# A change to a kernel

A Trainium2 kernel in raw Bass. Each change is traced through the code before it is run; then its result is given, and at the end why.

## The inputs

From the reference program:

~~~python
D_MODEL = 1024
BATCH = 1
SEQ = 256
DEPTH = 1
D_MIX = D_MODEL
RWKV_WIDTH = D_MIX // 2
RWKV_HEAD_DIM = 64
RWKV_HEADS = RWKV_WIDTH // RWKV_HEAD_DIM
DECAY_LORA = 64
ICLR_LORA = 64
GATE_LORA = 128
GLA_V_WIDTH = D_MIX - RWKV_WIDTH
GLA_HEADS = 4
GLA_DV = GLA_V_WIDTH // GLA_HEADS
GLA_DK = GLA_DV // 2
GLA_K_WIDTH = GLA_HEADS * GLA_DK
GLA_GATE_LORA = 16
GLA_TAU = 16.0
GLA_CHUNK = 16
N_GROUPS = 4
EXPERTS_PER_GROUP = 8
N_EXPERTS = N_GROUPS * EXPERTS_PER_GROUP
TOP_K = 2
D_EXPERT = 512
MOE_BLOCK = 128
RMS_EPS = 1e-6
RWKV_GN_EPS = 64e-5
RWKV_SPLITS = (RWKV_WIDTH, RWKV_WIDTH, RWKV_WIDTH, DECAY_LORA, DECAY_LORA, ICLR_LORA, ICLR_LORA, GATE_LORA)
GLA_SPLITS = (GLA_K_WIDTH, GLA_K_WIDTH, GLA_V_WIDTH, GLA_GATE_LORA, GLA_GATE_LORA, GLA_V_WIDTH)
RWKV_COLS = sum(RWKV_SPLITS)
D_IN_PROJ = RWKV_COLS + sum(GLA_SPLITS)
DEPTH_2 = 2
N_EVEN = (DEPTH_2 + 1) // 2
N_ODD = DEPTH_2 // 2
Q_BLOCK = 128
EPS = 1e-6
SB_HEADS = 8
SB_HEAD_DIM = 64
MLA_HEADS = 8
def setup_inputs(seed=0):
    out = dict(first_inputs(seed))
    for name, value in second_inputs(seed + 1).items():
        if name != "x":
            out[name + "_2"] = value
    return out
def setup_inputs(seed=0):
    import zlib
    import numpy as np
    out = dict(_drawn_inputs(seed))
    spreads = {}
    factors = {'rw_ln_b': 4.122,
     'moe_b_coarse': 3.5,
     'moe_b_fine': 3.016,
     'att_q_latent_norm_2': 5.425,
     'att_kv_latent_norm_2': 3.754,
     'att_q_norm_2': 3.385,
     'att_k_norm_2': 4.162,
     'ssm_norm_2': 42.958,
     'ssm_a_re_2': 200.0,
     'dffn_norm_2': 5.68,
     'moe_norm_2': 4.348,
     'ssm_a_im_2': 2.9,
     'ssm_log_dt_2': 2.913,
     'ssm_b_re_2': 2.863,
     'ssm_b_im_2': 3.255,
     'ssm_c_re_2': 2.995,
     'ssm_c_im_2': 2.827}
    for name, (base, spread) in spreads.items():
        noise = np.random.default_rng([zlib.crc32(name.encode()), seed]).standard_normal(out[name].shape)
        drawn = base * np.exp(spread * noise) if base else spread * noise
        out[name] = jnp.asarray(drawn.astype(out[name].dtype))
    for name, factor in factors.items():
        out[name] = (out[name] * factor).astype(out[name].dtype)
    return out
~~~

## The kernel

This version passes the check below. Parts that the changes do not touch are left out, as marked.

~~~python
from contextlib import ExitStack
import numpy as np
import concourse.bass as bass
from concourse import mybir
F32 = mybir.dt.float32
ALU = mybir.AluOpType
ACT = mybir.ActivationFunctionType
AXX = mybir.AxisListType.X
P = 128
T = 256
TT = T // P
D = 1024
KT = D // P
# ... lines 14 to 16 left out
NH = 8
HP = NH // 2
# ... lines 19 to 21 left out
DIRS = 2
W = NH * HD
EXPM = float(np.exp(np.float32(-0.5)))
EPS = 1e-6
# ... lines 26 to 35 left out
N_E1, F1 = 32, 512
N_E2, F2 = 8, 3584
FC = 512
NFC = F2 // FC
CAP = P
HALF = CAP // 2
QUART = CAP // 4
THIRDS = 3 * QUART
ROOM = (CAP, THIRDS, THIRDS) + (HALF,) * 5
# ... lines 45 to 99 left out
NCONST = _n
class Ring:
    def __init__(self, banks, filled, emptied, stages):
        self.banks, self.filled, self.emptied = banks, filled, emptied
        self.at, n = {}, 0
# ... lines 105 to 110 left out
    def claim(self, pe, n):
        if n >= len(self.banks):
            pe.wait_ge(self.emptied, n - len(self.banks) + 1)
        return self.bank(n)
    def claim_two(self, pe, n, after=-1):
        pe.wait_ge(self.emptied, max(n - len(self.banks) + 2, after + 1))
        return self.bank(n), self.bank(n + 1)
    def take(self, eng, n):
        eng.wait_ge(self.filled, n + 1)
        return self.bank(n)
    def landed(self, eng, n):
        eng.wait_ge(self.emptied, n + 1)
class Own:
    def __init__(self, eng, sem):
        self.eng, self.sem, self.n = eng, sem, 0
# ... lines 126 to 132 left out
def block_kernel(nc, a, out):
    ctx = ExitStack()
    with ctx:
        def sb(name, shape, dt=F32, stack=None):
            return (stack or ctx).enter_context(nc.sbuf_tensor(name, shape, dt))
        def sem(name):
            return ctx.enter_context(nc.semaphore(name))
        par = sb("par", [P, NPAR])
        rows = sb("rows", [P, NROW])
        con = sb("con", [P, NCONST])
        x_sb = sb("x_sb", [P, TT, D])
        xn = sb("xn", [P, TT, D])
        hT = sb("hT", [P, KT, T])
        st = sb("st", [P, 96])
        wr = sb("wr", [P, KT, 48])
        slot = [sb(f"slot{i}", [P, KT, FC]) for i in range(3)]
# ... lines 149 to 162 left out
        ident = cst("ident")
        low = ctx.enter_context(nc.psum_tensor("low", [P, 4, 512], F32))
        high = ctx.enter_context(nc.psum_tensor("high", [P, 4, 512], F32))
        psum = [low[:, i, :] for i in range(4)] + [high[:, i, :] for i in range(4)]
# ... lines 167 to 174 stand in the diff
        gc = sb("gc", [P, DIRS, 2, T], stack=gla)
        gce = sb("gce", [P, DIRS, 2, T], stack=gla)
        gP = sb("gP", [P, DIRS, 3, 2 * T], stack=gla)
        gPc = sb("gPc", [P, DIRS, 2 * NCH], stack=gla)
# ... lines 179 to 198 left out
        S = sb("S", [P, NCH, 4, HD], stack=rw)
# ... lines 200 to 204 left out
        a2 = sb("a2", [P, W], stack=rw)
# ... lines 206 to 211 left out
        bon = sb("bon", [P, TT, NH], stack=rw)
# ... lines 213 to 215 left out
        flat1 = slot[1][:].rearrange("p a b -> p (a b)")
# ... lines 217 to 220 left out
        flat0, flat2, flath = [x[:].rearrange("p a b -> p (a b)") for x in (slot[0], slot[2], hT)]
# ... lines 222 to 225 left out
        gate_ = pT[:, 4:8, :].rearrange("p a b -> p (a b)").rearrange("p (t w) -> p t w", t=TT)
# ... lines 227 to 236 left out
        att = ExitStack()
        sqkT = sb("sqkT", [P, 8, T], stack=att)
        sV = sb("sV", [P, TT, W], stack=att)
        lat = sb("lat", [P, TT, 416], stack=att)
# ... lines 241 to 246 left out
        qhT = sb("qhT", [MQK, NH, T], stack=att)
        khT = sb("khT", [MQK, NH, T], stack=att)
        rp = sb("rp", [P, 3, NH * MR // 2], stack=att)
        sqr = sb("sqr", [P, NH * MQK], stack=att)
        stt = sb("stt", [P, 8, NH], stack=att)
        flat_q = wq_up[:, :, :].rearrange("p a b -> p (a b)")
        pair_of = lambda x: x[:, 0:6 * P].rearrange("p (h c) -> p h c", h=2)
        sz = [pair_of(flat0[:, hp * 6 * P:hp * 6 * P + 6 * P]) for hp in range(HP)]
        soft_ = [pair_of(flat1[:, hp * 6 * P:hp * 6 * P + 6 * P]) for hp in range(HP)]
        fail = [pair_of(wkv_up[:, :]), pair_of(flat_q)]
        mz = [pair_of(xn[:, 0, :]), pair_of(flat_q[:, 6 * P:12 * P])]
        mp = [pair_of(xn[:, 1, :]), pair_of(kh[:, :, :, :].rearrange("p t h c -> p (t h c)"))]
        pTt = [pair_of(lat[:, :, :].rearrange("p a b -> p (a b)")), pair_of(flat1)]
        norms = [st[:, 32:48], flat0[:, 24 * P:24 * P + 16]]
        att.close()
        ssm = ExitStack()
        uT = sb("uT", [P, 4, STEP, NSTEP], stack=ssm)
        par16 = sb("par16", [P, 24, 16], stack=ssm)
# ... lines 265 to 298 left out
        ffn = ExitStack()
# ... lines 300 to 316 left out
        yacc = sb("yacc", [CAP, D], stack=ffn)
# ... lines 318 to 324 stand in the diff
        xT1 = flat3(xgT).rearrange("p (k t) -> p k t", k=KT)
        def down_tile(i, f):
            if i == 8:
                return flath[:, f * D:f * D + D] if f < 2 else ninth[f - 1]
            return slot[i][:, 2 * f:2 * f + 2, :].rearrange("p a b -> p (a b)")
        gq, uq = hact_[0:QUART, 0:FC], hact_[0:QUART, FC:2 * FC]
        part = hact_[0:2 * QUART, 2 * FC:4 * FC].rearrange("p (a b) -> p a b", a=2)
        hq = sg[:, :, :].rearrange("p a b -> p (a b)")[0:QUART, :]
        ffn.close()
# ... lines 334 to 340 stand in the diff
        router_in = sem("router_in")
        slot_in = [sem(f"slot_in{i}") for i in range(9)]
        v_filled, v_emptied = sem("v_filled"), sem("v_emptied")
        s_filled, s_emptied = sem("s_filled"), sem("s_emptied")
        dve_own, act_own = sem("dve_own"), sem("act_own")
# ... lines 346 to 379 left out
        stick_filled, stick_emptied = sem("stick_filled"), sem("stick_emptied")
# ... lines 381 to 396 left out
        gu_read = sem("gu_read")
        down_read = sem("down_read")
# ... lines 399 to 413 left out
        V = Ring(psum[0:4], v_filled, v_emptied, [
            ("ln1", 4), ("gl_z", 2)]
            + [(f"gl{d}_{n}", 2) for d in range(DIRS) for n in ("q", "h")] + [(f"gl{d}_{n}", 2) for n in ("own", "y") for d in range(DIRS)]
            + [("kk", 2)]
            + [(f"rw{d}_{n}", c) for d in range(DIRS) for n, c in (("l", 8), ("inv", inv_len), ("g", 2), ("r", 2), ("o", 2), ("s", 1), ("ya", 2), ("s1", 1), ("y", 2))]
            + [("mixT", 2), ("ln2", 3), ("route1", 1), ("ln2c", 1), ("route1b", 1), ("rank1", 1), ("count1", 1),
# ... lines 420 to 428 left out
        SOLVE_S = (("T3", 2), ("T4", 2), ("v0", 2), ("T5", 2), ("T6", 2), ("v1", 2), ("tam", 4), ("h", 2))
        SQK = (0, 2, 1, 3)
        S_ = Ring(psum[4:8], s_filled, s_emptied, [
# ... lines 432 to 438 stand in the diff
            + [("ffn", 7 * (NFC - 1)), ("ffn_last", 4 + 2), ("lag", 4), ("s5in", 16), ("glu", 4)])
# ... lines 440 to 494 left out
        def weight_load(e, j):
# ... lines 496 to 502 stand in the diff
            for j in range(3):
                use(f"f{u}_{j}", 2 if j == 2 else 3 * (u % 2) + j)
# ... lines 505 to 509 left out
        class Mixed:
            def __init__(self):
# ... lines 512 to 514 left out
                self.up_sum, self.y_half = sem("mixed_up_sum"), sem("mixed_y_half")
# ... lines 516 to 527 left out
                stages = []
# ... lines 529 to 561 left out
        class Quads:
            def __init__(self):
                self.filled, self.emptied = sem("quads_filled"), sem("quads_emptied")
                self.sel_ready, self.sel_weighted = sem("quads_sel_ready"), sem("quads_sel_weighted")
                self.hid_copied, self.y_copied = sem("quads_hid_copied"), sem("quads_y_copied")
                self.gate_sum, self.silu = sem("quads_gate_sum"), sem("quads_silu")
                self.hid_ready, self.y_half = sem("quads_hid_ready"), sem("quads_y_half")
                self.groups = N_E1 // 4
                stages = [(("x", 0), 2)]
                for e in range(N_E1):
# ... lines 572 to 576 left out
                    if j == 1:
                        stages.append((("selT", g), 1))
                    if j == 2 and g + 1 < self.groups:
# ... lines 580 to 590 stand in the diff
        RW_ORDER = (6, 2, 3, 0, 1, 4, 5, 7)
        def rw_item(i):
            return S_.at["rw_k"] + i if i < 3 else S_.at["rw_rest"] + i - 3
        def either(eng, x, inline, dense, packed, gathered=None):
# ... lines 595 to 602 left out
            eng.wait_ge(route_known, 1 if x is moe1 else 2)
# ... lines 604 to 620 left out
        ROOTS = by_tile_("ln1") + ["gla", "kk"] + by_tile_("gn", "ln2", "halves") + ["lat", "heads"] + \
# ... lines 622 to 625 left out
        def _(sp):
            def load(name, src, ring=None, item=None):
                if isinstance(ring, Ring):
                    sp.wait_ge(ring.filled, item + 1)
                elif ring is not None:
# ... lines 631 to 639 stand in the diff
            load("g1", win(1))
            sp.dma_start(con[:, P:NCONST], a["con"][:, P:NCONST]).then_inc(tables_in, 16)
# ... lines 642 to 648 left out
            sp.dma_start(a2[:], a["a2"]).then_inc(lora_in, 16)
# ... lines 650 to 662 left out
            sp.wait_ge(v_filled, V.at["rw0_y"] + 2)
            weight(1, 2, d1)
            sp.wait_ge(s_filled, S_.at["rw1_h"] + 2)
            weight(0, 1, u1)
            sp.wait_ge(v_filled, V.at["rw1_o"] + 2)
            weight(1, 0, g1)
            weight(1, 1, u1)
            sp.wait_ge(v_filled, V.at["rw1_y"] + 2)
# ... lines 671 to 678 left out
            sp.dma_start(ninth[0], last[:, 0:2 * D]).then_inc(slot_in[8], 16)
            for f in (2, 3):
                sp.dma_start(ninth[f - 1], last[:, f * D:f * D + D]).then_inc(slot_in[8], 16)
            for e in range(2, N_E1):
                if e < N_E1 - 1:
                    sp.wait_ge(gate_read, e - 1)
                    weight(e, 0, g1)
                    sp.wait_ge(gu_read, e - 1)
# ... lines 687 to 698 stand in the diff
            fg, fu, fd = a["dffn_w_gate_2"], a["dffn_w_up_2"], a["dffn_w_down_2"]
            def whole(name, src, ready=None, value=None):
                if ready is not None:
# ... lines 702 to 710 stand in the diff
            sp.dma_start(bL[:, 0], a["bT"]).then_inc(ssm_in, 16)
            sp.dma_start(bN, a["bN"]).then_inc(ssm_in, 16)
            whole("f1_0", fg[1])
# ... lines 714 to 725 left out
            sp.wait_ge(s_filled, S_.at["glu"] + 4)
# ... lines 727 to 731 left out
            for n in range(UNITS + 1):
                if n < UNITS:
# ... lines 734 to 741 left out
                    if n >= 2:
                        sp.wait_ge(gu_read, N_E1 + NFC + n - 1)
                    sp.dma_start(flat_slot(s + 1), u2_[chunk(n), :, :].rearrange("o p n -> (o p) n")
                                 ).then_inc(slot_in[s + 1], 16)
                if n:
                    s = 3 * ((n - 1) % 2) + 2
                    if n >= 3:
                        sp.wait_ge(down_read, N_E1 + NFC + n - 2)
# ... lines 750 to 752 left out
            for j in range(4):
                t, c = j // 2, j % 2
                sp.wait_ge(out_ready, j + 1)
                sp.dma_start(parts[:, t, c, :], x_sb[:, t, c * 512:c * 512 + 512]).then_inc(out_done, 16)
            sp.wait_ge(out_done, 64)
        @block.tensor
        def _(pe):
            def mm(o, l, r, start=True, stop=True):
                return nc.tensor.matmul(o, l, r, start=start, stop=stop)
# ... lines 762 to 772 left out
            def turned(name, t=TT - 1):
                V.landed(pe, tile_item(name, t, 1))
# ... lines 775 to 791 left out
            def project_T(o, w, c, width=P, x=hT):
                for k in range(KT):
                    last = mm(o, w[:, k, c:c + width], x[:, k, :], k == 0, k == KT - 1)
                return last
            def project(o, w, t, c, n, late=None):
                for k in range(KT):
                    if late is not None and k >= 4:
# ... lines 799 to 809 stand in the diff
                for k in range(2):
                    last = project_T(b[:, k * T:k * T + T], w, (2 * j + k) * P)
# ... lines 812 to 957 left out
            def solved(d, fill):
# ... lines 959 to 997 left out
                for l in range(2, NLEV + 1):
                    for t in range(TT):
                        if l == 2:
                            pe.wait_ge(inv_start, 2 * d + t + 1)
                        by_rows(base + inv_at["w", l, t], t, LA, X, base + inv_at["x", l - 1, t] + 1 if l > 2 else -1)
# ... lines 1003 to 1012 stand in the diff
                        if l < NLEV:
                            by_heads(base + inv_at["x", l, t], t, w_landed)
                        else:
                            V.landed(pe, w_landed)
                            b = V.bank(base + inv_at["xt", l, t])
                            for j in range(NH):
                                for e in half:
                                    last = mm(b[e, j * 64:j * 64 + 64], WM[e, t, 4 * (j % 2) + j // 2, :], XT[e, t, j, :])
# ... lines 1021 to 1026 stand in the diff
                    two = S_.claim_two(pe, S_.at[f"rw{d}_tam"] + 2 * t)
# ... lines 1028 to 1078 left out
            def gates():
                pe.wait_ge(gate_in, 16)
                pe.wait_ge(lora_act, 2)
                for t in range(TT):
                    b = S_.claim(pe, S_.at["rw1_gate"] + t)
                    mm(b[:, :], pT[:, 14, t * P:t * P + P], g2[:, :]).then_inc(S_.filled, 1)
            def other_half():
                for j in range(2):
                    b = S_.claim(pe, S_.at["rw1_mixg"] + j)
                    for k in range(2):
                        for t in range(TT):
                            c = W + (2 * j + k) * P
                            last = nc.tensor.transpose(b[:, k * T + t * P:k * T + t * P + P], xn[:, t, c:c + P], ident)
                    last.then_inc(S_.filled, 1)
            def bonus():
                pe.wait_ge(rk_ready, 1)
                b = S_.claim(pe, S_.at["rw1_bonus"])
                for t in range(TT):
                    for k in range(4):
                        last = mm(b[:, t * NH + 2 * k:t * NH + 2 * k + 2], kds[:, k, t * P:t * P + P],
                                  headk[:, k, :])
                last.then_inc(S_.filled, 1)
# ... lines 1101 to 1143 left out
            pe.wait_ge(rw_turned, 1)
# ... lines 1145 to 1153 stand in the diff
            for t in range(TT):
# ... lines 1155 to 1184 left out
            def expert_hidden(parity, loaded, hid, vn, blocks, at=None, x=hT):
                vf, ve, vp = hid
                i = 3 * parity if at is None else at
                gate, up = slot[i:i + 2]
                pe.wait_ge(slot_in[i], 16 * loaded[0])
                pe.wait_ge(slot_in[i + 1], 16 * loaded[1])
                for f in blocks:
# ... lines 1192 to 1194 left out
                    project_T(b[:, T:2 * T], up, f * P, P, x).then_inc(vf, 1)
# ... lines 1196 to 1214 left out
            def dense(x):
# ... lines 1216 to 1223 left out
                hid, out_ = (x.hid_filled, x.hid_emptied, 0), (x.out_filled, x.out_emptied, 0)
                pairs = x.count * x.nfc // 2
                whole = pairs - 1 if x is moe1 else pairs
# ... lines 1227 to 1252 left out
                def turn_hidden(n, bank, up_item):
                    pe.wait_ge(x.x_emptied, up_item + 1)
                    o = psum[bank % 4]
                    for f in range(4):
                        last = nc.tensor.transpose(o[:, f * CAP:f * CAP + CAP], hsb[:, f * P:f * P + P], ident)
                    last.then_inc(x.x_filled, 1)
                def down_proj(n, c, parity, arrived_, before, at=None):
                    j = 2 + (3 * parity if at is None else at)
                    pe.wait_ge(slot_in[j], 16 * arrived_)
                    pe.wait_ge(x.x_emptied, n + 1)
                    if c == 0 and before is not None:
                        pe.wait_ge(x.y_emptied, 2 * before + 2)
                    for h in range(2):
                        for f in range(4):
                            last = mm(psum[4 + h][:, :], hTs[:, f, :], down_tile(j, f)[:, h * 512:h * 512 + 512],
                                      c == 0 and f == 0, c == x.nfc - 1 and f == 3)
                        if c == x.nfc - 1:
                            last.then_inc(x.y_filled, 1)
                    if c < x.nfc - 1:
                        last.then_inc(down_read, 1)
# ... lines 1273 to 1338 left out
            def packed(x):
# ... lines 1340 to 1391 left out
                def turn_hidden(n):
                    ring.landed(pe, ring.at["hid", n])
                    o = ring.claim(pe, ring.at["hT", n])
                    w = ROOM[m.seq[n][0]]
                    for f in range(4):
                        last = nc.tensor.transpose(o[:, f * w:f * w + w], hsb[0:w, f * P:f * P + P], ident[0:w, 0:w])
                    last.then_inc(ring.filled, 1)
                def down_proj(n):
# ... lines 1400 to 1437 left out
                    if c < NFC - 1:
                        last.then_inc(down_read, 1)
# ... lines 1440 to 1478 left out
            def quads(x):
# ... lines 1480 to 1496 left out
                def turn_hidden(e, n):
                    pe.wait_ge(m.hid_ready, n)
                    o = ring.claim(pe, ring.at["hT", e])
                    for f in range(4):
                        last = nc.tensor.transpose(o[:, f * QUART:f * QUART + QUART], hq[:, f * P:f * P + P],
                                                   ident[0:QUART, 0:QUART])
                    last.then_inc(ring.filled, 1)
                def down_proj(e):
                    w = weights(e, 2)
                    ring.landed(pe, ring.at["hT", e])
                    o = ring.claim(pe, ring.at["y", e])
# ... lines 1508 to 1520 stand in the diff
                    pe.wait_ge(m.sel_weighted, g + 1)
# ... lines 1522 to 1525 left out
                for e in range(N_E1 - 2):
# ... lines 1527 to 1532 left out
                    if j == 2 and g + 1 < m.groups:
                        gather_quad(g + 1)
                    if e == N_E1 - 3:
# ... lines 1536 to 1547 stand in the diff
            def gather_quad(g):
# ... lines 1549 to 1571 left out
            def experts(x, rank_item, count_item, *sparse):
# ... lines 1573 to 1582 left out
                def rank_second():
                    mm(b[:, n:2 * n], cst("before"), msk[:, 1, 0:n], False, True).then_inc(V.filled, 1)
# ... lines 1585 to 1594 left out
                pe.wait_ge(normed, TT * NORMS.index("ln2" if x is moe1 else "moe") + TT)
# ... lines 1596 to 1610 left out
            keep_busy(V.claim(pe, tile_item("att", 0)), 5)
# ... lines 1612 to 1764 left out
                def product(i, left, right):
                    b = S_.claim(pe, n + i)
                    for k in range(2):
                        last = mm(b[:, :], left[:, k, :], right[:, k, :], k == 0, k == 1)
                    last.then_inc(S_.filled, 1)
# ... lines 1770 to 1880 left out
        def _(act):
            own = Own(act, act_own)
            def f(o, i, func, bias=0.0, scale=1.0, **k):
                return nc.scalar.activation(o, i, func, bias=bias, scale=scale, **k)
            def root(name, o, i):
                act.wait_ge(meansq, ROOTS.index(name) + 1)
                f(o, i, ACT.Sqrt).then_inc(rooted, 1)
            def empty(n, *moves):
                b = S_.take(act, n)
                for o, pick, scale in moves:
# ... lines 1891 to 1902 stand in the diff
            own.settle()
# ... lines 1904 to 1921 left out
            for t in range(TT):
                b = S_.take(act, S_.at["gl_og"] + t)
                f(ogs[:, t, :], b[:, :], ACT.Silu).then_inc(S_.emptied, 1)
# ... lines 1925 to 1970 left out
            for d in range(DIRS):
                for t in range(TT):
# ... lines 1973 to 1975 left out
                    empty(n + 2, (BKt[:, t, 1, :], whole, 1.0))
                if d == 0:
                    for t in range(TT):
# ... lines 1979 to 1997 stand in the diff
                        v = (l - 4) // 2
                        for r in range(2):
# ... lines 2000 to 2005 stand in the diff
                    for e in range(2):
                        empty(S_.at[f"rw{d}_tam"] + 2 * t + e,
                              (TAM[:, t, e:NH:2, :], lambda b: b[:, :].rearrange("p (k c) -> p k c", k=4), -1.0))
# ... lines 2009 to 2017 left out
            def gates(phase, n, credit, filled, emptied, done, blocks=range(4)):
                for h in blocks:
                    act.wait_ge(filled, n + h + 1)
                    act.wait_ge(emptied, n + h - 1 + credit)
                    b = V.bank(phase + h)
                    f(sg[:, h % 2, :], b[:, 0:T], ACT.Silu).then_inc(done, 1)
# ... lines 2024 to 2026 left out
            def gathered(x):
                def one(i, k, base, first, last):
                    at = {n: j for j, n in enumerate(x.items(first, last))}
                    ph = x.phase(k, first)
                    for c in range(x.nfc):
                        act.wait_ge(x.x_filled, base + at[f"gate{c}"] + 1)
# ... lines 2033 to 2035 left out
                        f(sgx[:, :], psum[(ph + at[f"gate{c}"]) % 4][:, :], ACT.Silu).then_inc(x.silu, 1)
# ... lines 2037 to 2041 left out
            def scale_tile(name, t):
                act.wait_ge(scaled_by, (0 if name == "ln2" else 2) + t + 1)
                f(xn[:, t, :], x_sb[:, t, :], ACT.Copy, scale=st[:, 84 + t:85 + t]).then_inc(normed, 1)
# ... lines 2045 to 2055 left out
            def quads(x):
                m, ring = quads1, quads1.ring
                def hid(e, n, before):
                    b = ring.take(act, ring.at["hid", e])
                    act.sem_inc(gate_read, 1)
                    act.sem_inc(gu_read, 1)
                    if before is not None:
                        ring.landed(act, ring.at["hid", before])
# ... lines 2064 to 2081 stand in the diff
            for t in range(TT):
                unread = xgT[:, t, :, :].rearrange("p a b -> p (a b)")
                for c in range(2):
# ... lines 2085 to 2087 left out
                    ins = f(xn[:, t, cols], scaled[:, t, cols], ACT.Square,
                            accum_out=st[:, 80 + 2 * t + c:81 + 2 * t + c])
# ... lines 2090 to 2098 left out
            def stick_copied(hp):
                for k in range(2):
                    b = sticks.take(act, sticks.at[f"z{hp}"] + k)
                    f(sz[hp][:, k, :], b[:, 0:3 * P], ACT.Copy).then_inc(sticks.emptied, 1)
# ... lines 2103 to 2109 left out
            def logs(pairs):
                own.settle()
                for hp in pairs:
                    f(soft_[hp], soft_[hp], ACT.Ln, bias=1.0).then_inc(z_soft, 1)
# ... lines 2114 to 2121 left out
            def stick_weights(hp):
                act.wait_ge(w_arg, hp + 1)
                f(sz[hp], sz[hp], ACT.Exp).then_inc(w_exp, 1)
# ... lines 2125 to 2218 left out
            def packed(x):
                m, ring = mix2, mix2.ring
                for n, (k, c) in enumerate(m.seq):
                    rows_ = slice(0, ROOM[k])
# ... lines 2223 to 2230 left out
                    f(sgx[rows_, :], src[rows_, :], ACT.Silu).then_inc(m.silu, 1)
# ... lines 2232 to 2236 left out
        def _(pool):
            own = Own(pool, pool_own)
            gps = nc.gpsimd
# ... lines 2240 to 2252 left out
            ends = GT[:, :, :, :].rearrange("p g k c -> p (g k) c")
# ... lines 2254 to 2259 stand in the diff
            pool.sem_inc(rw_kd, 1)
# ... lines 2261 to 2302 left out
            mul(gain_, gate_, over_tiles(row("ln_w"))).then_inc(rw_folded, 1)
# ... lines 2304 to 2308 left out
            mul(more_, more_, gate_).then_inc(rw_folded, 1)
# ... lines 2310 to 2315 left out
        def _(dve):
# ... lines 2317 to 2320 left out
            def ts(o, x, s1, op0, s2=None, op1=None):
                return vec.tensor_scalar(o, x, s1, s2, op0, op1) if op1 is not None else \
                    vec.tensor_scalar(o, x, s1, None, op0)
# ... lines 2324 to 2331 left out
            def flat(x):
                return x.rearrange("p a b -> p (a b)")
# ... lines 2334 to 2341 left out
            def sum_squares(t, c):
                cols = slice(c * 512, c * 512 + 512)
                own.settle()
                own(vec.tensor_tensor_reduce(out=xn[:, t, cols], in0=x_sb[:, t, cols], in1=x_sb[:, t, cols], scale=1.0,
                                             scalar=0.0, op0=ALU.mult, op1=ALU.add,
                                             accum_out=st[:, 2 * t + c:2 * t + c + 1]))
                own.settle()
                if c == 0:
                    own(ts(st[:, 2 * t:2 * t + 1], st[:, 2 * t:2 * t + 1], EPS * D, ALU.add))
# ... lines 2351 to 2359 left out
            def turned(name, t, j):
                b = V.take(dve, tile_item(name, t, j))
                tt(hT[:, 4 * j:4 * j + 4, t * P:t * P + P], b[:, :].rearrange("p (k c) -> p k c", k=4),
                   spread(pcol(name, 4 * j, 4), P), ALU.mult).then_inc(V.emptied, 1)
# ... lines 2364 to 2387 left out
            dve.wait_ge(x_in, 16)
# ... lines 2389 to 2398 stand in the diff
            turned("ln1", 0, 1)
            turned_tile("ln1", 1)
            for d in range(DIRS):
# ... lines 2402 to 2425 left out
            for d in range(DIRS):
# ... lines 2427 to 2430 left out
                tt(flat(gKh[:, d]), gP[:, d, 2, :], flat(qkT[:, 2:4, :]), ALU.mult).then_inc(gl_ops, 1)
# ... lines 2432 to 2768 left out
                def take(n):
                    dve.wait_ge(x.x_filled, n + 1)
# ... lines 2771 to 2830 left out
            def packed(x):
# ... lines 2832 to 2863 left out
                def outputs(n):
# ... lines 2865 to 2878 left out
                    else:
                        dve.wait_ge(m.yh_filled, m.lane(k) + 1)
                        vec.tensor_copy(yacch[:, :], psum[6][:, :]).then_inc(m.yh_emptied, 1)
                    dve.sem_inc(down_read, 1)
# ... lines 2883 to 2920 left out
            def quads(x):
# ... lines 2922 to 2927 left out
                def halves(o, b, i, j):
                    rows_ = slice(QUART * j, QUART * j + QUART)
                    return tt(o, b[rows_, :], part[rows_, i, :], ALU.add)
# ... lines 2931 to 2939 left out
                def both_halves(e, n):
                    b = ring.take(dve, ring.at["hid", e])
                    dve.wait_ge(m.hid_copied, n)
                    if n > 1:
                        dve.wait_ge(m.hid_ready, n - 1)
                    halves(gq[:, :], b, 0, 0).then_inc(m.gate_sum, 1)
                    halves(uq[:, :], b, 0, 1).then_inc(ring.emptied, 1)
                def product(e, n):
                    dve.wait_ge(m.silu, n)
                    ring.landed(dve, ring.at["hid", e])
# ... lines 2950 to 2965 stand in the diff
                        b = ring.take(dve, ring.at["selT", g])
                        vec.tensor_copy(selTq[:, :], b[:, 0:T]).then_inc(ring.emptied, 1)
                    if j == 2 and g + 1 < m.groups:
# ... lines 2969 to 2987 stand in the diff
            def in_order(b):
# ... lines 2989 to 3021 left out
            def choose_quad(g):
                m = quads1
                for t in range(TT):
                    ins = tt(by_expert(sel[:, g % 2, t, :]), tiled(cst("iota")[:, 0:QUART], 4),
                             spread(rank[:, t, 4 * g:4 * g + 4], QUART), ALU.is_equal)
                ins.then_inc(m.sel_ready, 1)
# ... lines 3028 to 3044 left out
            def half_scale(t, c):
                cols = slice(c * 512, c * 512 + 512)
                tt(scaled[:, t, cols], x_sb[:, t, cols], row("lnf")[:, cols], ALU.mult).then_inc(half_scaled, 1)
# ... lines 3048 to 3077 left out
            def half_norm(t):
# ... lines 3079 to 3082 left out
                signal(ts(xn[:, t, :], scaled[:, t, :], st[:, r.start + 1:r.stop], ALU.mult), normed,
                       TT * NORMS.index("att") + t + 1)
            half_means(0)
# ... lines 3086 to 3093 stand in the diff
                own(ts(x_sb[:, t, :], scaled[:, t, :], st[:, 32 + 2 * t:33 + 2 * t], ALU.mult))
# ... lines 3095 to 3517 left out
def layout(x):
# ... lines 3519 to 3525 left out
            x["moe_b_coarse"], x["moe_b_fine"]]
# ... lines 3527 to 3532 stand in the diff
    for r, (b, c) in enumerate((("ssm_b_re_2", "ssm_c_re_2"), ("ssm_b_im_2", "ssm_c_im_2"))):
# ... lines 3534 to 3542 left out
    w_in, att = x["w_in"], x["att_w_in_2"]
# ... lines 3544 to 3588 left out
~~~

## The check

Each version is built for the chip and then run in the instruction-level simulator with its race detector on. The run must end, and the outputs must be finite and agree with the reference within bounds. A version can fail by a data race, a semaphore race, a deadlock, NaN or inf, wrong values, a read of memory that it has not written, or a refusal by the build. The simulator fills memory that was never written with NaN and refuses most reads of bytes that still belong to an earlier tile.

## Change 1, to the kernel above

~~~diff
--- before.py
+++ after.py
@@ -167,8 +167,8 @@
         gla = ExitStack()
         qkT = sb("qkT", [P, 4, T], stack=gla)
         Vg = sb("Vg", [P, TT, W], stack=gla)
-        glT = sb("glT", [32, T], stack=gla)
-        gw2 = sb("gw2", [32, DIRS, T], stack=gla)
+        glT = sb("glT", [P, T], stack=gla)
+        gw2 = sb("gw2", [P, DIRS, T], stack=gla)
         ogs = sb("ogs", [P, TT, W], stack=gla)
         gz = sb("gz", [P, DIRS, 2 * T], stack=gla)
         ge = sb("ge", [P, DIRS, 2 * T], stack=gla)
@@ -318,7 +318,6 @@
         yq = sb("yq", [P, D], stack=ffn)
         selTq = sb("selTq", [P, T], stack=ffn)
         hTq = sb("hTq", [P, 4, QUART], stack=ffn)
-        hTl = sb("hTl", [P, 4, QUART], stack=ffn)
         hTh = hTs[:, :, :].rearrange("p a b -> p (a b)")[:, 0:4 * HALF].rearrange("p (a b) -> p a b", a=4)
         hact_ = hact[:, :, :, :].rearrange("p a b c -> p (a b c)")
         ninth = [flath, rows[:, 0:D], con[:, P:P + D]]
@@ -334,7 +333,9 @@
         first_in = sem("first_in")
         tables_in = sem("tables_in")
         rows_in = sem("rows_in")
-        x_in = sem("x_in")
+        x_in, x_second = sem("x_in"), sem("x_second")
+        tile_squared = sem("tile_squared")
+        warm_ready = sem("warm_ready")
         lora_in = sem("lora_in")
         up_in = sem("up_in")
         ssm_in = sem("ssm_in")
@@ -432,7 +433,8 @@
             ("gl_g", 1), ("gl_qk", 2), ("gl_v", 2), ("gl0_kt", 1), ("gl1_kt", 1), ("gl_og", 2),
             ("rw_k", 3), ("rw0_lora", 4), ("rw_rest", 5), ("rw0_tr", 6), ("vt", 2), ("rw0_T2", 1), ("rw1_lora", 2), ("rw0_T2b", 1), ("rw1_lora_a", 2)]
             + [(f"rw0_{n}", c) for n, c in SOLVE_S]
-            + [(f"rw1_{n}", c) for n, c in (("tr", 6), ("gate", 2), ("mixg", 2), ("bonus", 1), ("T2", 1), ("T2b", 1)) + SOLVE_S]
+            + [(f"rw1_{n}", c) for n, c in (("tr", 6), ("T2", 1), ("mixg", 2), ("T2b", 1)) + SOLVE_S[:3]
+               + (("gate", 2), ("T5", 2), ("bonus", 1)) + SOLVE_S[4:]]
             + [("lat", 2)] + [(f"sqk{j}", 1) for j in SQK] + [("headsT", 8), ("sv0", 1), ("turned0", 2), ("turned1", 2), ("sv1", 1)]
             + [("stick0", 1), ("latent0", 1), ("stick1", 1), ("latent1", 1), ("turned2", 2), ("turned3", 2)]
             + [("stick2", 1), ("stick3", 1), ("latent2", 1), ("latent3", 1)]
@@ -496,7 +498,7 @@
             if weight_slot(e, j) == 8:
                 return 16 * len(ninth)
             return 16 * (moe1_use[weight_slot(e, j)] + (1 if weight_slot(e, j) > 5 else e // 2 + 1))
-        for n, i in (("a3", 0), ("a0", 1), ("a1", 2), ("a2", 3), ("p0", 4), ("p1", 5)):
+        for n, i in (("a3", 3), ("a0", 4), ("p1", 5), ("a1", 1), ("a2", 0), ("p0", 2)):
             use(n, i)
         ffn_use = list(uses)
         for u in range(NFC):
@@ -580,11 +582,10 @@
                         stages.append((("x", g + 1), 2))
                     if e == N_E1 - 3:
                         stages.append((("hid", N_E1 - 1), 1))
-                    if e == N_E1 - 2:
-                        stages.append((("hT", N_E1 - 1), 1))
                     if e < N_E1 - 1:
-                        stages.append((("hT", e), 1))
-                    stages.append((("y", e), 1))
+                        stages += [(("hT", e), 1), (("y", e), 1)]
+                    if e == N_E1 - 3:
+                        stages += [(("hT", N_E1 - 1), 1), (("y", N_E1 - 1), 1)]
                 stages.append((("z", self.groups - 1), 4))
                 self.ring = Ring(psum, self.filled, self.emptied, stages)
         quads1 = Quads()
@@ -631,9 +632,10 @@
                     sp.wait_ge(ring, item)
                 i, n = loads[name]
                 sp.dma_start(slot[i][:, 0:src.shape[1], 0:src.shape[2]], src).then_inc(slot_in[i], 16)
-            sp.dma_start(x_sb[:], a["x"][0].rearrange("(t p) d -> p t d", p=P)).then_inc(x_in, 16)
+            sp.dma_start(x_sb[:, 0, :], a["x"][0, 0:P, :]).then_inc(x_in, 16)
+            sp.dma_start(ident, a["con"][:, 0:P]).then_inc(first_in, 16)
             sp.dma_start(par[:], a["par"]).then_inc(first_in, 16)
-            sp.dma_start(ident, a["con"][:, 0:P]).then_inc(first_in, 16)
+            sp.dma_start(x_sb[:, 1, :], a["x"][0, P:T, :]).then_inc(x_second, 16)
             load("g2", a["w_in_gate"])
             load("g0", win(0))
             sp.dma_start(gw2[:], a["gw2"]).then_inc(tables_in, 16)
@@ -687,12 +689,12 @@
                     weight(e, 1, u1)
                     sp.wait_ge(down_read, e - 1)
                     weight(e, 2, d1)
-            load("a3", a["att_w_latent"], gu_read, N_E1)
+            load("a3", a["att_w_latent"], gu_read, N_E1 - 2)
             load("a0", a["att_w_in_2"][0])
-            load("a1", a["att_w_in_2"][1], down_read, N_E1 - 1)
+            load("p1", a["att_w_out_2"][1], down_read, N_E1 - 2)
+            load("a1", a["att_w_in_2"][1], gu_read, N_E1)
             load("a2", a["att_w_in_2"][2])
-            load("p0", a["att_w_out_2"][0])
-            load("p1", a["att_w_out_2"][1])
+            load("p0", a["att_w_out_2"][0], down_read, N_E1)
             sp.wait_ge(mixed, 3)
             sp.dma_start(wq_up[:], a["att_w_q_up_2"][0].rearrange("(t p) n -> p t n", p=P)).then_inc(up_in, 16)
             sp.dma_start(wkv_up[:], a["att_w_kv_up_2"][0]).then_inc(up_in, 16)
@@ -702,9 +704,9 @@
                     sp.wait_ge(ready, value)
                 i, _ = loads[name]
                 sp.dma_start(flat_slot(i), src).then_inc(slot_in[i], 16)
-            whole("f0_2", fd[0], s_filled, S_.at["sqk3"] + 1)
             whole("f0_0", fg[0], s_filled, S_.at["stick3"] + 1)
             whole("f0_1", fu[0], s_filled, S_.at["latent3"] + 1)
+            whole("f0_2", fd[0], v_filled, V.at["wout2"] + 3)
             sp.wait_ge(v_filled, V.at["wout2b"] + 1)
             sp.dma_start(cT, a["cT"]).then_inc(ssm_in, 16)
             sp.dma_start(lamF, a["lamF"]).then_inc(ssm_in, 16)
@@ -799,11 +801,18 @@
                         S_.landed(pe, S_.at[f"{late}{k - 4}"])
                     last = mm(o, hT[:, k, t * P:t * P + P], w[:, k, c:c + n], k == 0, k == KT - 1)
                 return last
+            pe.wait_ge(warm_ready, 1)
+            for _ in range(11):
+                mm(psum[7][:, 0:T], ogs[:, 0, 0:P], ogs[:, 0, 0:T])
             pe.wait_ge(first_in, 32)
             turn_both("ln1")
             turned("ln1")
             w = arrived(pe, "g2")
-            project_T(S_.claim(pe, S_.at["gl_g"])[0:32, 0:T], w, 0, 32).then_inc(S_.filled, 1)
+            b = S_.claim(pe, S_.at["gl_g"])
+            for r in range(2):
+                for i in range(4):
+                    last = mm(b[32 * i:32 * i + 32, 0:T], w[:, 4 * r + i, 0:32], hT[:, 4 * r + i, :], r == 0, r == 1)
+            last.then_inc(S_.filled, 1)
             def gla_scores(j):
                 w = arrived(pe, "g0")
                 b = S_.claim(pe, S_.at["gl_qk"] + j)
@@ -1003,10 +1012,14 @@
                         turned_X(l, t)
                         if l == 2 and d == 0:
                             lora(1, t)
+                        if (l, t, d) == (2, 0, 1):
+                            other_half()
                     if l < NLEV:
                         products(d, base + inv_at["mq", l, (l - 2) // 2], (l - 2) // 2, 1, range(2 * (l % 2), 2 * (l % 2) + 2))
                     else:
                         own_values(1)
+                    if (l, d) == (5, 1):
+                        bonus()
                     for t in range(TT):
                         S_.landed(pe, turned_item(d, l, t))
                         w_landed = base + inv_at["w", l, t] + 1
@@ -1021,6 +1034,8 @@
                             last.then_inc(V.filled, 1)
                     if l == 4:
                         own_values(0)
+                        if d:
+                            gates()
                 S_.landed(pe, S_.at[f"rw{d}_v1"] + 1)
                 for t in range(TT):
                     V.landed(pe, base + inv_at["xt", NLEV, t])
@@ -1145,9 +1160,6 @@
             states(0, lambda i: operands(1, i))
             for t in range(TT):
                 local(1, t)
-            gates()
-            other_half()
-            bonus()
             solved(1, lambda i: mixed_half(1, 0, range(4 + i, 5 + i)))
             states(1, lambda i: mixed_half(0, 0, range(4 + i, 5 + i)))
             mixed_half(0, 0, range(6, 8))
@@ -1508,13 +1520,15 @@
                     for q in range(2):
                         for i in range(4):
                             f = q + 2 * (i // 2)
-                            last = mm(o[QUART * i:QUART * i + QUART, :], (hTq if e < N_E1 - 1 else hTl)[:, f, :],
+                            last = mm(o[QUART * i:QUART * i + QUART, :], hTq[:, f, :],
                                       down_tile(w, f)[:, (i % 2) * 512:(i % 2) * 512 + 512], q == 0, q == 1)
                     last.then_inc(ring.filled, 1)
                 def scatter(g):
-                    ring.landed(pe, ring.at["y", 4 * g + 3])
+                    pe.wait_ge(m.y_half, 4 * g + 4)
                     for j in range(4):
                         t, c = j // 2, j % 2
+                        if j == 1:
+                            ring.landed(pe, ring.at["y", 4 * g + 3 - (g == m.groups - 1)])
                         mm(ring.claim(pe, ring.at["z", g] + j)[:, :], selTq[:, t * P:t * P + P],
                            yq[:, c * 512:c * 512 + 512]).then_inc(ring.filled, 1)
                 def turn_choice(g):
@@ -1536,12 +1550,12 @@
                         hidden(N_E1 - 1)
                     turn_hidden(e, e + 1)
                     down_proj(e)
+                turn_hidden(N_E1 - 1, N_E1 - 1)
+                down_proj(N_E1 - 1)
                 hidden(N_E1 - 2)
-                turn_hidden(N_E1 - 1, N_E1 - 1)
                 keep_busy(ring.claim(pe, ring.at["hT", N_E1 - 2]), 5)
                 turn_hidden(N_E1 - 2, N_E1)
                 down_proj(N_E1 - 2)
-                down_proj(N_E1 - 1)
                 keep_busy(ring.claim(pe, ring.at["z", m.groups - 1]), 4)
                 scatter(m.groups - 1)
                 keep_busy(V.claim(pe, tile_item("att", 0)), 4)
@@ -1891,12 +1905,16 @@
                     last = f(o, pick(b), ACT.Copy, scale=scale)
                 last.then_inc(S_.emptied, 1)
             whole = lambda b: b[:, :]
-            for t in range(TT):
-                root(f"ln1{t}", st[:, 6 + t:7 + t], st[:, 4 + t:5 + t])
+            root("ln10", st[:, 6:7], st[:, 4:5])
+            act.wait_ge(x_second, 16)
+            for c in range(2):
+                last = f(gz[:, c, :], x_sb[:, 1, c * 512:c * 512 + 512], ACT.Square, accum_out=st[:, 2 + c:3 + c])
+            last.then_inc(tile_squared, 1)
+            root("ln11", st[:, 7:8], st[:, 5:6])
             def gla_scores(j):
                 empty(S_.at["gl_qk"] + j, (qkT[:, 2 * j:2 * j + 2, :].rearrange("p a b -> p (a b)"), whole,
                                            0.125 if j == 0 else 1.0))
-            empty(S_.at["gl_g"], (glT[:, :], lambda b: b[0:32, 0:T], 1.0))
+            empty(S_.at["gl_g"], (glT[:, :], lambda b: b[:, 0:T], 1.0))
             gla_scores(0)
             V.landed(act, V.at["gl_z"] + 1)
             own(f(ge[:, :, :], gz[:, :, :], ACT.Abs))
@@ -1979,19 +1997,15 @@
                         empty(S_.at["vt"] + t, (Vt[:, t, :], whole, 1.0))
                     act.wait_ge(shifted, 8)
                     f(pT[:, 14, :], pT[:, 14, :], ACT.Sigmoid).then_inc(lora_act, 1)
-                if d:
-                    for t in range(TT):
-                        empty(S_.at["rw1_gate"] + t, (gate_[:, t, :], whole, 1.0))
-                    for j in range(2):
-                        empty(S_.at["rw1_mixg"] + j, (hT[:, 4 + 2 * j:6 + 2 * j, :].rearrange("p a b -> p (a b)"),
-                                                      whole, 1.0))
-                    empty(S_.at["rw1_bonus"], (bon[:, :, :].rearrange("p a b -> p (a b)"),
-                                               lambda b: b[:, 0:TT * NH], 1.0))
                 for l in range(2, NLEV + 1):
                     for t in range(TT):
                         empty(turned_item(d, l, t), (XT[:, t].rearrange("p j c -> p (j c)"), whole, 1.0))
                         if l == 2 and d == 0:
                             rates(1, t)
+                        if (l, t, d) == (2, 0, 1):
+                            for j in range(2):
+                                empty(S_.at["rw1_mixg"] + j, (hT[:, 4 + 2 * j:6 + 2 * j, :].rearrange("p a b -> p (a b)"),
+                                                              whole, 1.0))
                     if d == 0 and l == 4:
                         decays(1, (0,))
                     if l in (4, NLEV):
@@ -2000,6 +2014,12 @@
                             empty(S_.at[f"rw{d}_v{v}"] + r,
                                   (AM[:, v, 4 * r:4 * r + 4, 64:128],
                                    lambda b: b[:, 0:256].rearrange("p (k c) -> p k c", k=4), 1.0))
+                    if (l, d) == (4, 1):
+                        for t in range(TT):
+                            empty(S_.at["rw1_gate"] + t, (gate_[:, t, :], whole, 1.0))
+                    if (l, d) == (5, 1):
+                        empty(S_.at["rw1_bonus"], (bon[:, :, :].rearrange("p a b -> p (a b)"),
+                                                   lambda b: b[:, 0:TT * NH], 1.0))
                     if d == 0 and l > 4:
                         decays(1, ((1, 2), (3, 4))[l - 5])
                 for t in range(TT):
@@ -2064,18 +2084,20 @@
                     f(part[:, 0, :], b[2 * QUART:CAP, :], ACT.Copy).then_inc(m.hid_copied, 1)
                     act.wait_ge(m.gate_sum, n)
                     f(sgx[0:QUART, :], gq[:, :], ACT.Silu).then_inc(m.silu, 1)
-                for e in range(N_E1):
-                    if e < N_E1 - 2:
-                        hid(e, e + 1, e - 1 if e else None)
-                    if e == N_E1 - 3:
-                        hid(N_E1 - 1, N_E1 - 1, N_E1 - 3)
-                    if e == N_E1 - 2:
-                        hid(e, N_E1, N_E1 - 1)
+                def out_(e, before):
                     b = ring.take(act, ring.at["y", e])
                     act.sem_inc(down_read, 1)
-                    if e:
-                        ring.landed(act, ring.at["y", e - 1])
+                    if before is not None:
+                        ring.landed(act, ring.at["y", before])
                     f(part[:, 1, :], b[2 * QUART:CAP, :], ACT.Copy).then_inc(m.y_copied, 1)
+                for e in range(N_E1 - 2):
+                    hid(e, e + 1, e - 1 if e else None)
+                    if e == N_E1 - 3:
+                        hid(N_E1 - 1, N_E1 - 1, e)
+                    out_(e, e - 1 if e else None)
+                out_(N_E1 - 1, N_E1 - 3)
+                hid(N_E1 - 2, N_E1, N_E1 - 1)
+                out_(N_E1 - 2, N_E1 - 1)
             either(act, moe1, False, dense, quads, gathered)
             f(st[:, 94:95], cst("ones")[:, 0:1], ACT.Sqrt)
             scaled = hact[:, :, :, :].rearrange("p t a b -> p t (a b)")
@@ -2254,6 +2276,7 @@
             def end_decays(d):
                 gps.tensor_tensor(ends, cst("eye2").unsqueeze(1).to_broadcast([P, 4 * NCH, HD]),
                                   Pc[:, d, :].unsqueeze(2).to_broadcast([P, 4 * NCH, HD]), ALU.mult).then_inc(rw_ends, 1)
+            gps.memset(ogs[:, 0, 0:T], 0.0).then_inc(warm_ready, 1)
             S_.landed(pool, S_.at["rw0_lora"] + 3)
             pool.wait_ge(shifted, 3)
             keys(0, kds[:, :, :])
@@ -2389,10 +2412,10 @@
             for c in range(2):
                 sum_squares(0, c)
             mean("ln1", 0)
-            for c in range(2):
-                sum_squares(1, c)
             scale("ln1", 0)
             dve.wait_ge(first_in, 32)
+            dve.wait_ge(tile_squared, 1)
+            own(ts(st[:, 2:3], st[:, 2:3], EPS * D, ALU.add))
             mean("ln1", 1)
             turned("ln1", 0, 0)
             scale("ln1", 1)
@@ -2950,16 +2973,21 @@
                     tt(hq[:, :], uq[:, :], sgx[0:QUART, :], ALU.mult).then_inc(m.hid_ready, 1)
                 def hidden_turned(e):
                     b = ring.take(dve, ring.at["hT", e])
-                    vec.tensor_copy(flat((hTq if e < N_E1 - 1 else hTl)[:, :, :]), b[:, 0:P]).then_inc(ring.emptied, 1)
-                for e in range(N_E1):
+                    vec.tensor_copy(flat(hTq[:, :, :]), b[:, 0:P]).then_inc(ring.emptied, 1)
+                def down_halves(e, n):
+                    b = ring.take(dve, ring.at["y", e])
+                    dve.wait_ge(m.y_copied, n)
+                    rows_ = slice(QUART * (e % 4), QUART * (e % 4) + QUART)
+                    halves(yq[rows_, 0:512], b, 1, 0).then_inc(m.y_half, 1)
+                    halves(yq[rows_, 512:1024], b, 1, 1).then_inc(ring.emptied, 1)
+                for e in range(N_E1 - 2):
                     g, j = e // 4, e % 4
                     if j == 0:
                         weigh(g)
-                    if e < N_E1 - 2:
-                        both_halves(e, e + 1)
-                        if j == 1 and g + 1 < m.groups:
-                            choose_quad(g + 1)
-                        product(e, e + 1)
+                    both_halves(e, e + 1)
+                    if j == 1 and g + 1 < m.groups:
+                        choose_quad(g + 1)
+                    product(e, e + 1)
                     if j == 0 and g:
                         add(g - 1)
                     if j == 1:
@@ -2969,19 +2997,16 @@
                         places(g + 1)
                     if e == N_E1 - 3:
                         both_halves(N_E1 - 1, N_E1 - 1)
-                    if e == N_E1 - 2:
-                        both_halves(e, N_E1)
-                        hidden_turned(N_E1 - 1)
-                        product(e, N_E1)
-                    if e < N_E1 - 1:
-                        hidden_turned(e)
+                    hidden_turned(e)
                     if e == N_E1 - 3:
                         product(N_E1 - 1, N_E1 - 1)
-                    b = ring.take(dve, ring.at["y", e])
-                    dve.wait_ge(m.y_copied, e + 1)
-                    rows_ = slice(QUART * j, QUART * j + QUART)
-                    halves(yq[rows_, 0:512], b, 1, 0).then_inc(m.y_half, 1)
-                    halves(yq[rows_, 512:1024], b, 1, 1).then_inc(ring.emptied, 1)
+                    down_halves(e, e + 1)
+                hidden_turned(N_E1 - 1)
+                down_halves(N_E1 - 1, N_E1 - 1)
+                both_halves(N_E1 - 2, N_E1)
+                product(N_E1 - 2, N_E1)
+                hidden_turned(N_E1 - 2)
+                down_halves(N_E1 - 2, N_E1)
                 add(m.groups - 1)
                 dve.wait_ge(m.y_half, N_E1)
                 ring.landed(dve, ring.total - 1)
@@ -3086,8 +3111,8 @@
             half_norm(0)
             half_means(1)
             turned("att", 0, 0)
+            turned("att", 0, 1)
             half_norm(1)
-            turned("att", 0, 1)
             turned("att", 1, 0)
             turned("att", 1, 1)
             for t in range(TT):
@@ -3527,6 +3552,7 @@
     gw2 = np.zeros((32, 2, 256), f)
     gw2[0:16, 0] = x["gla_gw2_f"][0]
     gw2[16:32, 1] = x["gla_gw2_b"][0]
+    gw2 = np.tile(gw2, (4, 1, 1))
     bT = np.zeros((4, 2, 16, 4, 2, 2, 64), f)
     bN = np.zeros((2, 64, 16, 2, 2, 16), f)
     cT = np.zeros((2, 64, 16, 2, 2, 16), f)
~~~

### Trace

1. Hunks in order.
- `glT`, `gw2` go from 32 to P partitions.
- `hTl` is removed.
- New semaphores: `x_second`, `tile_squared`, `warm_ready`.
- The S_ order for rw1 changes.
- Slots: a3→3, a0→4, p1→5, a1→1, a2→0, p0→2.
- The quads ring tail is reordered.
- x is loaded in two DMAs.
- Waits change for the attention loads and for f0_2.
- PE warm-up writes psum[7]; gl_g uses four column tiles.
- `other_half`, `gates`, `bonus` move into the level loop on PE and ACT.
- `scatter` waits are split.
- ACT squares tile 1 of x into `gz`.
- Pool gets a memset of `ogs`.
- The DVE ln1 head, DVE quads tail and att turns are reordered.
- `gw2` is tiled on the host.

2. Space: does `glT` at P partitions grow anything? Bytes per partition are unchanged (T fp32), and a tensor of fewer partitions reserves those bytes on all 128. `hTl` frees 512 bytes.

3. gl_g: group i writes partitions 32i..32i+31 with k=i (start) and k=4+i (stop). The Trainium skill's PSUM page puts the zero region at bank × quadrant, so the four groups do not clear each other. ACT copies `b[:, 0:T]`, 128 rows. The host array becomes (128,2,256) by `np.tile`, so a 128-row contraction sums the four partials. The gl_z matmul line is left out.

4. Warm-up: who writes `ogs[:, 0, 0:T]`? The Pool memset, with `pe.wait_ge(warm_ready, 1)` behind it. psum[7] next belongs to S_ item 3 (gl_v 0), written by the same PE queue later, and its reader waits for that fill. ACT's later write of `ogs` waits for gl_og, filled by PE after the warm-up.

5. x split: ACT waits `x_second` 16, then writes `gz[:, c, :]` (512 wide, the size of its input) and accumulates to st 2 and 3. DVE waits `tile_squared` before touching st 2, and later reads of tile 1 by DVE stand behind the same wait. Does `own(ts(st[:, 2:3] ...))` settle before `mean("ln1", 1)` reads it? `sum_squares` settles at its end for c=1, so the old `mean` could rely on that. The body of `mean` is left out. The skill says a same-engine read after a write is not safe without a wait, so this stays a risk.

6. rw1 ring: items are tr, T2, mixg(2), T2b, T3, T4, v0, gate(2), T5, bonus, T6, v1, tam, h. PE at l=2, t=0 does T2 and then `other_half`; t=1 gives T2b. At l=4: T4, `own_values(0)`, `gates()`. At l=5: T5, then `bonus()`. At l=6: T6, then `own_values(1)`. ACT empties T2, mixg, T2b, T3, T4, v0, gate, T5, bonus in the same order. `SOLVE_S[:3]` and `[4:]` leave out only T5, which is named by hand. Reads of `kds` and `xn` move later; their overwriters are left out.

7. Quads tail, real numbers. The ring near the end is hid31, hT29, y29, hT31, y31, hid30, hT30, y30, z. PE: down_proj(29), turn_hidden(31,31), down_proj(31), hidden(30), turn_hidden(30,32), down_proj(30).
- ACT: hid(29,30), hid(31,31,29), out_(29), out_(31,29), hid(30,32,31), out_(30,31).
- DVE: product 29, both_halves 31, hidden_turned(29), product 31, down_halves(29,30), hidden_turned(31), down_halves(31,31), then expert 30.
- Is `hTq` overwritten while down_proj(29) reads it? DVE took y29 first, so no. The same holds between y31 and hidden_turned(30). `hq` is rewritten for 31 only after hT29 was taken.

8. `scatter`: y_half 4g+4 covers the c=0 halves of all four experts. From j=1 the wait is on y of 4g+3, or of 30 in the last group, where y30 follows y31 in the ring. g=0: 4 and y3. g=7: 32 and y30. Both meet their increments.

9. Slot release after moe1. `gu_read` 30 means hid of experts 0..29, so slots 3 and 4 are free. `down_read` 30 frees slot 5. `gu_read` 32 frees 1 and 0, and `down_read` 32 frees 2. f0_2 now waits for `wout2` + 3, since p0 sits in slot 2; the order of those items is left out. Releases before loading hold.

10. Next, who writes over slots 0 and 1 while attention still reads them? `sz[hp]` is `flat0[:, hp*6*P : hp*6*P + 6*P]`, which is slot[0] columns 0..3071 over the four pairs, that is k rows 0..5. `soft_` is the same area of slot[1]. Before, slot 0 held a3, used for `lat`, first in the ring, and slot 1 held a0, whose use appears early. Now slot 0 holds a2.

11. What reads a2? att blocks 0, 1, 2 look like q, k, v of 512 columns; sqk0..3 cover eight 128-column chunks of q and k, leaving a2 for sv0 and sv1, which fill `sV`. The old f0_2 wait on sqk3 over a1's slot agrees: a1 is finished at sqk3.

12. When is `sz` first written? `f(sz[hp][:, k, :], b[:, 0:3 * P], ACT.Copy)` runs as soon as `sticks.take` of z{hp} is met. z0 needs only q and k chunks, for which SQK = (0, 2, 1, 3) is arranged. The S_ ring has sqk*, headsT, sv0, turned0, turned1, sv1, stick0. There are four `turned` stages and four `stick` stages, one per pair. By SQK, `sz[0]` and `sz[1]` are likely written in slot 0 before PE issues sv1, which projects with all eight k rows of a2.

13. Does a printed wait hold `stick_copied` until sv1 has read slot 0? It waits only for the sticks item. Nothing on ACT names sv1 in the printed lines, and the ring order places sv1 behind turned1. No printed wait holds ACT's writes of `flat0` behind PE's read of a2, and sv1 would multiply overwritten rows. The PE lines for z are left out; if all z came after sv1 the hazard would vanish, but the order in SQK speaks against it.

14. att turns on DVE: the items are t0 j0, t0 j1, then t1, still the ring's order, and `half_norm(1)` merely moves behind one turn.

15. Weighing. The quads tail, rw1 ring and warm-up close. The `mean` settle is a possible same-engine race. The heavier finding is a2 in slot 0 under `sz`: no printed wait holds ACT's writes of `sz` behind PE's value projection. The race detector would meet that before values are compared. The forecast is a data race, with doubt because the deciding PE order is inferred from the ring.

Verdict before the run: it fails with a data race (chance of passing: 42 in 100).

### Result

The version failed with a data race.

~~~text
RaceCondition: Single-core race (core 0)
WRITE(slot1) without proper synchronization with prior op READ(slot1) which is PE instruction #3272, but this WRITE is only synchronized with PE instructions through #3271.
Prior Instruction I-5835 :  PE Matmult wait:S[slot_in1]>=320 out=[dt.float32@high_set+512:[[2048, 128], [1, 256]]] in=[dt.float32@hT_set:[[2048, 128], [1, 256]], dt.float32@slot1_set+256:[[4096, 128], [1, 128]]] start_tensor_calc=True stop_tensor_calc=False tile_size=(128, 128) tile_position=(0, 0) 
Current Instruction I-11095 : ACT Activation wait:S[stick_emptied]>=2 out=[dt.float32@slot1_set:[[4096, 128], [1, 768]]] in=[dt.float32@slot0_set:[[4096, 128], [1, 768]], 0, 1, 0] func=ActivationFunctionType.Abs  update:S[act_own]++1
~~~

## Trying a fix

The current instruction is ACT's `Abs` from `sz[0]` into `soft_[0]`, columns 0..767 of slot 1; it waits only for `stick_emptied` 2. The prior one is PE #3272, which reads column 256 of slot 1 with `hT`: the k = 0, first matmul of a1's second pair, so likely sqk3. ACT is ordered only through #3271. The pair `("a1", 1)` set this off: slot 1 held a0, finished by sqk1, and slot 0 held a3, finished after `lat`. The same slip stands in slot 0, where `sz` and `norms[1]` now lie over a2 until sv1. The scratch needs dead weights beneath it. Slots 3 and 4 now hold a3 and a0, so the aliases should follow them; moving a3 and a0 back would lose the early loads.

~~~diff
--- before.py
+++ after.py
@@ -252,11 +252,7 @@
         flat_q = wq_up[:, :, :].rearrange("p a b -> p (a b)")
         pair_of = lambda x: x[:, 0:6 * P].rearrange("p (h c) -> p h c", h=2)
-        sz = [pair_of(flat0[:, hp * 6 * P:hp * 6 * P + 6 * P]) for hp in range(HP)]
-        soft_ = [pair_of(flat1[:, hp * 6 * P:hp * 6 * P + 6 * P]) for hp in range(HP)]
         fail = [pair_of(wkv_up[:, :]), pair_of(flat_q)]
         mz = [pair_of(xn[:, 0, :]), pair_of(flat_q[:, 6 * P:12 * P])]
         mp = [pair_of(xn[:, 1, :]), pair_of(kh[:, :, :, :].rearrange("p t h c -> p (t h c)"))]
-        pTt = [pair_of(lat[:, :, :].rearrange("p a b -> p (a b)")), pair_of(flat1)]
-        norms = [st[:, 32:48], flat0[:, 24 * P:24 * P + 16]]
         att.close()
         ssm = ExitStack()
@@ -331,4 +327,9 @@
         hq = sg[:, :, :].rearrange("p a b -> p (a b)")[0:QUART, :]
         ffn.close()
+        read_a3, read_a0 = [slot[i][:, :, :].rearrange("p a b -> p (a b)") for i in (3, 4)]
+        sz = [pair_of(read_a3[:, hp * 6 * P:hp * 6 * P + 6 * P]) for hp in range(HP)]
+        soft_ = [pair_of(read_a0[:, hp * 6 * P:hp * 6 * P + 6 * P]) for hp in range(HP)]
+        pTt = [pair_of(lat[:, :, :].rearrange("p a b -> p (a b)")), pair_of(read_a0)]
+        norms = [st[:, 32:48], read_a3[:, 24 * P:24 * P + 16]]
         first_in = sem("first_in")
         tables_in = sem("tables_in")
~~~

The scratch again overlies a3 and a0, with the read order of the passing version, while a1 and a2 keep slots 1 and 0 to themselves. No tensor is added. The next printed load into slot 3, f1_0, waits for `wout2b`, behind the sticks. The definitions stand after `ffn.close()`, where all slots should exist. Risks are left-out code that names `flat0` or `flat1` in attention, an alias built from `sz` earlier, and a later fault such as the `mean` settle. Chance of passing: 66 in 100.

The patched version passed the check.

The run confirms that moving the scratch to slots 3 and 4 clears the reported race and lets the whole check pass; the patched version was not run on a chip. It cures the fault, keeps the early loads of a3 and a0, and adds no wait. No run tested the slot 0 or slot 1 half alone. The cause guessed sqk3, and the reads until sv1, from left-out lines.

## Why change 1 failed

The rule is from the Trainium skill's overview page: engines order themselves only through semaphores, and unsynchronised access to the same memory is a real hazard. A scratch view laid over weights therefore needs a wait behind their last read.

Before change 1 the weights below had, by ring order, been read earlier: a3 for `lat`, a0 by sqk1. A chip could be harmed too: sqk3, and likely sv1, may read overwritten weights (not run).

The trace in hindsight. The forecast was right, and the family of cause too, but the pair differs: the trace blamed `sz` over a2 in slot 0, while the message names `soft_` over a1 in slot 1.

Step 10 came closest by noting both aliases. Step 11 even says "a1 is finished at sqk3", yet a1's new slot was never tested against `soft_`. The slot 0 hazard is likely by ring order; the message does not show it, and the patched version removes its ground as well.

Step 13, "Nothing on ACT names sv1", rested on left-out lines; steps 11 and 12 inferred the PE order. The `mean` doubt of step 5 is settled for the check: the patched version keeps those lines and passes.

To carry over. When weights move to other slots, list every scratch view laid over the old and the new slots, and for each find the wait that puts its first write after the last read of the weights now under it.
